# A change to a kernel

A Trainium2 kernel in raw Bass. Each change is traced through the code before it is run; then its result is given, and at the end why.

## The inputs

From the reference program:

~~~python
D_MODEL = 1024
BATCH = 1
SEQ = 1024
DEPTH = 2
HEAD_DIM = 64
RET_HEADS = 8
NSA_HEADS = 8
NSA_KV_GROUPS = 2
NSA_GROUP_SIZE = NSA_HEADS // NSA_KV_GROUPS
RET_W = RET_HEADS * HEAD_DIM
NSA_W = NSA_HEADS * HEAD_DIM
NSA_KV_W = NSA_KV_GROUPS * HEAD_DIM
N_BRANCHES = 3
EVEN_IN_W = 4 * RET_W + NSA_W + 2 * N_BRANCHES * NSA_KV_W + NSA_HEADS * N_BRANCHES
RET_CHUNK = 128
CMP_STRIDE = 16
CMP_BLOCK = 2 * CMP_STRIDE
CMP_HIDDEN = 128
SEL_BLOCK = 64
TOP_N = 8
WINDOW = 256
NSA_QBLOCK = 64
CONV_WIDTH = 3
N_GROUPS = 4
EXPERTS_PER_GROUP = 8
N_EXPERTS = N_GROUPS * EXPERTS_PER_GROUP
TOP_K_IN_GROUP = 2
D_EXPERT = 256
MOE_ROW_BLOCK = 256
N_EVEN = (DEPTH + 1) // 2
N_ODD = DEPTH // 2
RMS_EPS = 1e-6
NEG_INF = -1e30
F32 = jnp.float32
kernel_name = "hybrid_retention_nsa_shortconv_hmoe"
_drawn_inputs = setup_inputs
def setup_inputs(seed: int = 0) -> dict:
    key = jax.random.key(seed)
    k = jax.random.split(key, 24)
    nrm = lambda kk, shape, sc: jax.random.normal(kk, shape, F32) * sc
    d = HEAD_DIM
    return {
        "x": nrm(k[0], (BATCH, SEQ, D_MODEL), 1.0),
        "mix_norm_g": 1.0 + nrm(k[1], (DEPTH, D_MODEL), 0.02),
        "ffn_norm_g": 1.0 + nrm(k[2], (DEPTH, D_MODEL), 0.02),
        "ev_w_in": nrm(k[3], (N_EVEN, D_MODEL, EVEN_IN_W), D_MODEL ** -0.5),
        "ev_cmp_pe": nrm(k[4], (N_EVEN, 2, CMP_BLOCK, d), 0.1),
        "ev_w_cmp1": nrm(k[5], (N_EVEN, 2, CMP_BLOCK * d, CMP_HIDDEN), (CMP_BLOCK * d) ** -0.5),
        "ev_w_cmp2": nrm(k[6], (N_EVEN, 2, CMP_HIDDEN, d), CMP_HIDDEN ** -0.5),
        "ev_q_norm_g": 1.0 + nrm(k[7], (N_EVEN, d), 0.02),
        "ev_k_norm_g": 1.0 + nrm(k[8], (N_EVEN, N_BRANCHES, d), 0.02),
        "ev_ret_norm_g": 1.0 + nrm(k[9], (N_EVEN, d), 0.02),
        "ev_w_out": nrm(k[10], (N_EVEN, RET_W + NSA_W, D_MODEL), (RET_W + NSA_W) ** -0.5),
        "od_w_in": nrm(k[11], (N_ODD, D_MODEL, 3 * D_MODEL), D_MODEL ** -0.5),
        "od_conv_w": nrm(k[12], (N_ODD, CONV_WIDTH, D_MODEL), CONV_WIDTH ** -0.5),
        "od_conv_b": nrm(k[13], (N_ODD, D_MODEL), 0.01),
        "od_w_out": nrm(k[14], (N_ODD, D_MODEL, D_MODEL), D_MODEL ** -0.5),
        "moe_wg_group": nrm(k[15], (DEPTH, D_MODEL, N_GROUPS), D_MODEL ** -0.5),
        "moe_bg_group": nrm(k[16], (DEPTH, N_GROUPS), 0.01),
        "moe_wg_expert": nrm(k[17], (DEPTH, D_MODEL, N_EXPERTS), D_MODEL ** -0.5),
        "moe_bg_expert": nrm(k[18], (DEPTH, N_EXPERTS), 0.01),
        "moe_w_gate": nrm(k[19], (DEPTH, N_EXPERTS, D_MODEL, D_EXPERT), D_MODEL ** -0.5),
        "moe_w_up": nrm(k[20], (DEPTH, N_EXPERTS, D_MODEL, D_EXPERT), D_MODEL ** -0.5),
        "moe_w_down": nrm(k[21], (DEPTH, N_EXPERTS, D_EXPERT, D_MODEL), D_EXPERT ** -0.5),
    }
def setup_inputs(seed=0):
    import zlib
    import numpy as np
    out = dict(_drawn_inputs(seed))
    spreads = {}
    factors = {'ev_q_norm_g': 3.473, 'ev_k_norm_g': 3.525, 'od_conv_b': 3.837, 'moe_bg_group': 3.819}
    for name, (base, spread) in spreads.items():
        noise = np.random.default_rng([zlib.crc32(name.encode()), seed]).standard_normal(out[name].shape)
        drawn = base * np.exp(spread * noise) if base else spread * noise
        out[name] = __import__('jax').numpy.asarray(drawn.astype(out[name].dtype))
    for name, factor in factors.items():
        out[name] = (out[name] * factor).astype(out[name].dtype)
    return out
~~~

## The kernel

This version passes the check below. Parts that the changes do not touch are left out, as marked.

~~~python
import numpy as np
import concourse.bass as bass
from concourse import mybir
from contextlib import ExitStack
F32 = mybir.dt.float32
F32R = mybir.dt.float32r
BF16 = mybir.dt.bfloat16
I32 = mybir.dt.int32
ALU = mybir.AluOpType
ACT = mybir.ActivationFunctionType
X = mybir.AxisListType.X
ds = bass.ds
P = 128
S = 1024
D = 1024
NT = S // P
KT = D // P
HD = 64
RH = 8
NH = 8
G = 2
R = NH // G
RET_W = RH * HD
NSA_W = NH * HD
KV_W = G * HD
N_BRANCH = 3
IN_W = 4 * RET_W + NSA_W + 6 * KV_W + NH * N_BRANCH
C_NQ = 4 * RET_W
C_KC = C_NQ + NSA_W
C_VC, C_KS, C_VS, C_KW, C_VW, C_NG = (C_KC + KV_W * n for n in range(1, 7))
CMP_STRIDE = 16
CMP_HID = 128
NC_ = S // CMP_STRIDE
SEL = 64
NS = S // SEL
# ... lines 36 to 42 left out
COLS = 512
class Pool_:
    ENOUGH = 80
    used_up = []
    def __init__(self, nc, name, whole=False, clear=True):
        self.nc, self.name, self.ctx, self.used, self.whole, self.clear = nc, name, ExitStack(), [], whole, clear
        if whole:
            Pool_.used_up = []
# ... lines 51 to 59 left out
    def sb(self, name, shape, dt=F32, side=None):
        return self.ctx.enter_context(self.nc.sbuf_tensor(f"{self.name}_{name}", shape, dt, side=side))
    def sb_twice(self, name, shape, dt=F32R, side="right"):
        with self.nc.sbuf_tensor(f"{self.name}_{name}", shape, dt, side=side) as first:
            pass
        return first, self.sb(name + "_again", shape, F32, side=side)
    def ps(self, name, shape, dt=F32):
        return self.ctx.enter_context(self.nc.psum_tensor(f"{self.name}_{name}", shape, dt))
    def sem(self, name):
        self.used.append(self.nc.alloc_semaphore(f"{self.name}_{name}"))
        return self.used[-1]
    def sems(self, name, n=2):
        return [self.sem(f"{name}{j}") for j in range(n)]
def row_of(vec, n=P):
    return bass.AP(tensor=vec.tensor, offset=vec.offset, ap=[[0, n]] + [list(x) for x in vec.ap])
def warm_up(pe, bank, a, b, n=18):
    for _ in range(n):
        pe.matmul(bank, a, b, start=True, stop=True)
class Region:
    def __init__(self, m):
        self.all = m.sb("region", [P, 2 * KT * COLS])
# ... lines 81 to 90 left out
        nq, kv = NT * NSA_W, NT * 2 * KV_W
# ... lines 92 to 103 left out
    def __init__(self, m):
        self.all = m.sb("split", [P, 4 * KT * COLS], F32R, side="right")
# ... lines 106 to 119 left out
class FirstWeights:
    def __init__(self, m, w, region):
        self.w_k = w.rearrange("(k p) n -> p k n", p=P)
        self.raw = [region.block(b) for b in range(2)]
        self.loaded = m.sems("first_loaded", 4)
    def load(self, sp, b):
# ... lines 126 to 146 stand in the diff
        decay = xin[:, 0, :].rearrange("p (a b n) -> p a b n", a=2, b=PAIRS)
        q_decay = xin[:, 1, 0:RET_W].rearrange("p (b n) -> p b n", b=PAIRS)
# ... lines 149 to 151 left out
        qdT = xn[:, 1, 0:RET_W].rearrange("p (b n) -> p b n", b=PAIRS)
        y_sq = xn[:, 1, RET_W:2 * RET_W]
# ... lines 154 to 160 stand in the diff
        ps_kv = m.ps("ps_kv", [P, 2 * PAIRS, HD])
        ps = m.ps("ps", [P, BANKS, COLS])
# ... lines 163 to 171 stand in the diff
        const_loaded, chunk_loaded, gate_loaded, y_stored = (
            m.sem("const_loaded"), m.sems("chunk_loaded"), m.sems("gate_loaded"), m.sems("y_stored"))
        q_turned, T_ready, qd_ready, kd_ready, scored, decayed = (
            m.sem(n) for n in ("q_turned", "T_ready", "qd_ready", "kd_ready", "scored", "decayed"))
        kv_ready, state_ready, y_ready, y_taken, y_summed, y_rooted, silus, y_done = (
# ... lines 177 to 183 stand in the diff
            eng.wait_ge(stage_stored[q % 4], 16 * (q // 4 + 1))
        with nc.Block(no_gpsimd_drain=True) as block:
            @block.sync
# ... lines 187 to 200 stand in the diff
                for t in range(2, NT):
                    load_rows(t)
                for b in range(1, n_blocks):
# ... lines 204 to 213 stand in the diff
            def _(pool):
                def load_chunk(c):
# ... lines 216 to 218 left out
                    pool.dma_start(qkv[:, c % 2, :], out[c * P:(c + 1) * P, 0:3 * RET_W]).then_inc(chunk_loaded[c % 2], 16)
                def load_gate(c):
                    in_memory(pool, GATE, c)
                    if c >= 2:
# ... lines 223 to 229 stand in the diff
                                     (ret_gains[:], row_of(ret_gain))):
# ... lines 231 to 243 left out
                    pool.wait_ge(y_stored[s], 16 * (NT // 2))
# ... lines 245 to 259 stand in the diff
                def take_turned(t):
                    act.wait_ge(turned, t + 1)
                    act.activation(xT_hi[:, :, t * P:(t + 1) * P], ps_t[t % 2], ACT.Copy).then_inc(x_high, 1)
# ... lines 263 to 274 left out
                def take_weighed(c):
# ... lines 276 to 280 left out
                    act.activation(y[:, c % 2, :].rearrange("p (b a d) -> p a b d", a=2, d=HD), halves, ACT.Copy
                                   ).then_inc(y_taken, 1)
# ... lines 283 to 298 stand in the diff
                        store(0, t - 1)
# ... lines 300 to 312 left out
                            take_weighed(chunk)
# ... lines 314 to 329 stand in the diff
                    dve.tensor_tensor(xT_lo[:, :, at], ps_t[t % 2], xT_hi[:, :, at].bitcast(F32), ALU.subtract).then_inc(x_low, 1)
                def take(b, t):
                    q, n = b * NT + t, wide[b]
# ... lines 333 to 339 stand in the diff
                    dve.tensor_tensor(kd.rearrange("p (h d) -> p h d", d=HD),
                                      qkv[:, c % 2, RET_W:2 * RET_W].rearrange("p (h d) -> p h d", d=HD),
                                      k_decay[:].unsqueeze(2).to_broadcast([P, RH, HD]), ALU.mult).then_inc(kd_ready, 1)
# ... lines 343 to 348 left out
                def norm_weighed(c):
# ... lines 350 to 364 left out
                    dve.drain()
# ... lines 366 to 386 stand in the diff
                        dve.wait_ge(const_loaded, 16 * 5)
# ... lines 388 to 398 left out
                            norm_weighed(chunk)
# ... lines 400 to 419 stand in the diff
                    last.then_inc(multiplied, 1)
# ... lines 421 to 444 left out
                def weigh(c):
# ... lines 446 to 453 left out
                    for b in range(PAIRS):
                        for a in range(2):
                            at = slice(a * HD, (a + 1) * HD)
# ... lines 457 to 466 stand in the diff
                        turn(t + 2)
# ... lines 468 to 481 left out
    def __init__(self, m, w_gate, w_up, w_down, region):
        self.first_rows = region.rows()
        self.gu, self.down, self.xg = [region.gate_up()], [region.down()], [self.first_rows[:, e, :] for e in range(2)]
        self.gu_loaded, self.down_loaded = m.sems("gu_loaded", EXPERT_BUFFERS), m.sems("down_loaded", EXPERT_BUFFERS)
        self.piece_hi, self.piece_lo = m.sems("piece_hi", 3), m.sems("piece_lo", 3)
        self.w_gate, self.w_up, self.w_down = w_gate, w_up, w_down
# ... lines 488 to 508 left out
        for j, src in enumerate((self.w_gate, self.w_up)):
# ... lines 510 to 516 left out
    def __init__(self, m, table, xn_dram):
        self.idx = m.sb("idx", [P, NE, 2], I32)
        self.loaded = m.sem("idx_loaded")
        self.gathered = m.sems("gathered", EXPERT_BUFFERS)
        self.table = table.rearrange("(s e) c -> s e c", e=NE)
        self.xn_dram = xn_dram
# ... lines 523 to 533 left out
    HALF = KT // 2
# ... lines 535 to 537 left out
        raw = ahead.raw
# ... lines 539 to 542 left out
        w_hi, w_lo = data.split.projection()
        h = m.sb("h", [P, RS, D])
        xn = m.sb("xn", [P, 2, D])
        hT = m.sb("hT", [P, 2, KT, P])
        gains = m.sb("gains", [P, D])
        wr = m.sb("wr", [P, KT, NL])
        gains_T = m.sb("gains_T", [P, KT])
        bias = m.sb("bias", [P, NL])
        eps = m.sb("eps", [P, 1])
        ssq, root, rstd = (m.sb(n, [P, NT]) for n in ("ssq", "root", "rstd"))
# ... lines 553 to 562 left out
        small = m.sb("small", [P, 8, NT])
        top, gsum, best, second, e2, den, least = (small[:, j, :] for j in range(7))
        most_f = m.sb("most_f", [P, 1])
        ps_o = m.ps("ps_o", [P, 2, D])
        ps_t = m.ps("ps_t", [P, KT, P])
# ... lines 568 to 572 left out
        multiplied, h_ready, summed, rooted, normed = (
            m.sem(n) for n in ("multiplied", "h_ready", "summed", "rooted", "normed"))
        turned, hT_ready, logits, logits_out = (m.sem(n) for n in ("turned", "hT_ready", "logits", "logits_out"))
# ... lines 576 to 580 left out
        with nc.Block(no_gpsimd_drain=True) as block:
# ... lines 582 to 655 left out
                def high(p):
                    b, c = divmod(p, 2)
                    at = slice(c * HALF, (c + 1) * HALF)
                    act.wait_ge(raw_loaded[p], 16)
                    act.activation(w_hi[:, b, at, :], raw[b][:, at, :], ACT.Copy).then_inc(w_high, 1)
# ... lines 661 to 667 left out
                def take_turned(t):
                    act.wait_ge(turned, t + 1)
                    if t >= 2:
                        act.wait_ge(logits, t - 1)
                    act.activation(hT[:, t % 2, :, :], ps_t[:], ACT.Copy).then_inc(hT_ready, 1)
# ... lines 673 to 897 left out
    def __init__(self, m, name, src, region):
        self.src, self.rows, self.loaded = src, region.stream_rows(), m.sems(name, NT)
# ... lines 900 to 905 left out
def experts(nc, name, data, lists, slots, most, ident, following):
    U, B = 8, EXPERT_BUFFERS
    STEPS = NE // U
    with Pool_(nc, name) as m:
# ... lines 910 to 916 left out
        ps_t = m.ps("ps_t", [P, 2, 2 * P])
        ps_y = m.ps("ps_y", [P, D])
        xg, gu_loaded, down_loaded = data.xg, data.gu_loaded, data.down_loaded
        HALF = KT // 2
# ... lines 921 to 929 left out
        h_turned, h_hi_ready, h_lo_ready, y_out = (m.sem(n) for n in ("h_turned", "h_hi_ready", "h_lo_ready", "y_out"))
# ... lines 931 to 958 left out
        with nc.Block(no_gpsimd_drain=True) as block:
            @block.sync
            def _(sp):
                def load_weights(expert, u, split):
                    sp.wait_ge(piece_lo[SECOND], split)
                    data.load_gate_up(sp, expert, u % B)
                    sp.wait_ge(piece_lo[DOWN], split)
                    data.load_down(sp, expert, u % B)
# ... lines 967 to 1143 left out
            def _(dve):
# ... lines 1145 to 1186 left out
                dve.memset(data.later_rows, 0.0).then_inc(zeroed, 1)
# ... lines 1188 to 1208 stand in the diff
    with Pool_(nc, name) as m:
        raw = region.conv_weights()
        xin, x_loaded = ahead_rows.rows, ahead_rows.loaded
        place = z_places[0][:].rearrange("p k n -> p (k n)")
        xn = place[:, 0:2 * D].rearrange("p (u n) -> p u n", u=2)
        raw_0 = place[:, 2 * D:2 * D + 3 * KT * P].rearrange("p (j k n) -> p j k n", j=3, k=KT)
        ya = z_places[1][:].rearrange("p k n -> p (k n)").rearrange("p (u c n) -> p u c n", u=YA, c=2)
        xT_hi, xT_lo = m.sb("xT_hi", [P, KT, S], F32R), m.sb("xT_lo", [P, KT, S], F32R)
        w_hi = m.sb("w_hi", [P, 3, KT, P], F32R)
        w_lo = m.sb("w_lo", [P, 3, KT, P], F32R)
        taps = m.sb("taps", [P, KT, 3])
        bias = m.sb("bias", [P, KT])
        gains = m.sb("gains", [P, D])
        eps = m.sb("eps", [P, 1])
        ssq, root, rstd = (m.sb(n, [P, NT]) for n in ("ssq", "root", "rstd"))
# ... lines 1224 to 1227 left out
        ps = m.ps("ps", [P, 3, S])
        ps_t = m.ps("ps_t", [P, KT, P])
        ya_loaded = m.sems("ya_loaded", YA)
        gain_loaded, eps_ready, stored = m.sem("gain_loaded"), m.sem("eps_ready"), m.sem("stored")
        mixed, summed, rooted, normed, turned, x_high, x_low = (
            m.sem(n) for n in ("mixed", "summed", "rooted", "normed", "turned", "x_high", "x_low"))
        raw_loaded, hi_ready, lo_ready = m.sems("raw_loaded", 3), m.sems("hi_ready", 3), m.sems("lo_ready", 3)
# ... lines 1235 to 1282 left out
                def take_turned(t):
                    act.wait_ge(turned, t + 1)
                    act.activation(xT_hi[:, :, t * P:(t + 1) * P], ps_t[:], ACT.Copy).then_inc(x_high, 1)
                def high(i, j):
                    act.wait_ge(raw_loaded[j], 16 * i + 16)
                    act.wait_ge(product[j], i)
                    here = raw_0 if isinstance(i, int) and i == 0 else raw
                    act.activation(w_hi[:, j, :, :], here[:, j, :, :], ACT.Copy).then_inc(hi_ready[j], 1)
# ... lines 1291 to 1330 left out
                def rest(t):
                    at = slice(t * P, (t + 1) * P)
                    dve.wait_ge(x_high, t + 1)
                    dve.tensor_tensor(xT_lo[:, :, at], ps_t[:], xT_hi[:, :, at].bitcast(F32), ALU.subtract).then_inc(x_low, 1)
# ... lines 1335 to 1380 left out
                def turn(t):
                    pe.wait_ge(normed, t + 1)
                    pe.wait_ge(x_low, t)
                    for k in range(KT):
                        last = pe.transpose(ps_t[:, k, :], xn[:, t % 2, k * P:(k + 1) * P], cst.ident[:])
                    last.then_inc(turned, 1)
# ... lines 1387 to 1418 left out
    con = {}
# ... lines 1420 to 1434 left out
# ... lines 1435 to 1444 stand in the diff
    L = CMP_STRIDE
    BATCHES = 4
    BATCH = NT // BATCHES
# ... lines 1448 to 1465 stand in the diff
# ... lines 1466 to 1478 left out
        ps_t = bank[0:HD, 6, G * HD:G * HD + G * NC_].rearrange("p (g n) -> p g n", g=G)
        ps_v = bank[:, 5, 0:G * HD].rearrange("p (g d) -> p g d", g=G)
        ps_s = [bank[:, 3 + 2 * u:5 + 2 * u, :].rearrange("p t (h n) -> p t h n", h=NH) for u in range(2)]
# ... lines 1482 to 1492 stand in the diff
# ... lines 1493 to 1500 left out
        tiled = proj.rearrange("(t p) n -> p t n", p=P)
# ... lines 1502 to 1526 stand in the diff
                sp.dma_start(keep.gate[:], tiled[:, :, C_NG:IN_W]).then_inc(small_loaded, 16)
                sp.dma_start(keep.ext[:], con["ext"].rearrange("p (t h j) -> p t h j", t=NT, h=NH)).then_inc(ext_loaded, 16)
                sp.dma_start(keep.key_ext[HD:HD + KEY_EXT, :, :], con["key_ext"].rearrange("p (b s) -> p b s", b=2)
                             ).then_inc(rest_loaded, 16)
# ... lines 1531 to 1536 left out
            def _(pool):
# ... lines 1538 to 1549 left out
# ... lines 1550 to 1561 stand in the diff
                        act.wait_ge(rows_ext_loaded, 16)
                    if t >= 2:
                        act.wait_ge(n_turned, ROUNDS * (t - 1))
                    act.activation(qa[:, t % 2, :, HD:QR], q_rows[:, t, :, :], ACT.Copy).then_inc(rows_added, 1)
# ... lines 1566 to 1594 left out
                def take_turned(t):
                    act.wait_ge(p_turned, t + 1)
                    if t >= 2:
                        act.wait_ge(o_done, t - 1)
                    act.activation(pT[:, t % 2, :, :], ps_p[t % 2], ACT.Copy).then_inc(pT_ready, 1)
# ... lines 1600 to 1627 left out
            def _(dve):
# ... lines 1629 to 1716 left out
                dve.memset(eps[:], EPS).then_inc(eps_ready, 1)
                dve.memset(xb[HD:P, :, :, :, NC_ - 1:NC_], 0.0)
                dve.memset(keep.v_cmp[:], 0.0)
# ... lines 1720 to 1743 stand in the diff
# ... lines 1744 to 1760 left out
            def _(pe_):
# ... lines 1762 to 1814 left out
                def weigh(b):
# ... lines 1816 to 1823 left out
                    for t in tiles:
# ... lines 1825 to 1827 left out
                        for a in range(NH // 2):
# ... lines 1829 to 1844 stand in the diff
# ... lines 1845 to 2113 left out
            def _(sp):
                for b in range(2):
                    ahead.load(sp, b)
# ... lines 2117 to 2167 left out
def trunk(nc, a, con, out):
    ctx = ExitStack()
    with ctx:
        def dram(name, shape, dt=F32):
            return nc.dram_tensor(name, shape, dt).ap()
        proj = dram("proj", [S, IN_W])
        mixer = dram("mixer", [S, RET_W])
        stream = [dram(f"stream{j}", [S, D]) for j in range(3)]
        xn = dram("xn", [S, D])
        table = dram("table", [NE * CAP, 2], I32)
        slots = dram("slots", [2 * S, D])
        with Pool_(nc, "all", whole=True) as top:
            cst = Constants(top)
# ... lines 2181 to 2188 stand in the diff
            following = [NextRows(top, f"rows{layer}_loaded", stream[2 * layer], region) for layer in range(2)]
# ... lines 2190 to 2193 left out
            def route(layer, name, xT_hi, xT_lo, ahead, residual, data, lists, rows=None):
                project_and_route(nc, name, xT_hi, xT_lo, ahead, residual, stream[2 * layer], a["ffn_norm_g"][layer, :],
                                  a["moe_wg_group"][layer, :, :], a["moe_bg_group"][layer, :],
# ... lines 2197 to 2205 stand in the diff
                attended = held.sb("attended", [P, NT, NSA_W], side="right")
# ... lines 2207 to 2214 stand in the diff
# ... lines 2215 to 2221 left out
            with Pool_(nc, "odd") as held:
                lists, data = Lists(held, table, xn), expert_data(1, held, region)
                (zT_hi, zT_lo), z_places = zip(*(held.sb_twice(n, [P, KT, S]) for n in ("zT_hi", "zT_lo")))
                with Pool_(nc, "oddz") as m:
                    ahead = FirstWeights(m, a["od_w_out"][0, :, :], region)
# ... lines 2227 to 2239 left out
        rows, x_loaded = ahead_rows.rows, ahead_rows.loaded
# ... lines 2241 to 2244 left out
            def _(sp):
                for t in range(NT):
                    for c in range(2):
                        at = c * S + t * P
                        sp.dma_start(ya[:, t, c, :], slots[at:at + P, :]).then_inc(ya_loaded[t], 16)
# ... lines 2250 to 2261 left out
            def _(act):
                for t in range(NT):
                    act.wait_ge(mixed, t + 1)
                    act.dma_start(out[t * P:(t + 1) * P, :], rows[:, t, :]).then_inc(stored, 16)
                act.wait_ge(stored, 16 * NT)
class Constants:
    def __init__(self, m):
        self.ident, self.ones, self.before = (m.sb(n, [P, P]) for n in ("ident", "ones", "before"))
        self.iota, self.iota_i = m.sb("iota", [P, 64]), m.sb("iota_i", [P, 2, 64], I32)
        self.from_64 = m.sb("from_64", [P, 64])
# ... lines 2272 to 2283 left out
    con = {n: given(f"con_{n}", v) for n, v in sparse_constants(shape_constants()).items()}
# ... lines 2285 to 2288 left out
~~~

## The check

Each version is built for the chip and then run in the instruction-level simulator with its race detector on. The run must end, and the outputs must be finite and agree with the reference within bounds. A version can fail by a data race, a semaphore race, a deadlock, NaN or inf, wrong values, a read of memory that it has not written, or a refusal by the build. The simulator fills memory that was never written with NaN and refuses most reads of bytes that still belong to an earlier tile.

## Change 1, to the kernel above

~~~diff
--- before.py
+++ after.py
@@ -126,21 +126,23 @@
         for c in range(2):
             at = slice(c * (KT // 2), (c + 1) * (KT // 2))
             sp.dma_start(self.raw[b][:, at, :], self.w_k[:, at, b * COLS:(b + 1) * COLS]).then_inc(self.loaded[2 * b + c], 16)
-def project_and_retain(nc, name, src, gain, w, width, out, ret_gain, con, y_out, cst, region, ahead):
+def project_and_retain(nc, name, src, gain, w, width, out, ret_gain, con, y_out, cst, region, ahead, early):
     n_blocks = -(-width // COLS)
     wide = [min(COLS, width - b * COLS) for b in range(n_blocks)]
     HALF = KT // 2
     XS, BANKS = 3, 3
     PAIRS = RH // 2
-    VALUES, GATE, QUERIES = 2, 3, 4
+    VALUES, GATE, QUERIES, KEYS = 2, 3, 4, 5
     with Pool_(nc, name) as m:
         raw, qkv, gate = region.weights_and_chunks()
+        before_head_rows = m.sb("before_head_rows", [P, early.ROWS], side="right")
+        w_lo = m.sb("w_lo", [P, 2, KT, COLS], F32R, side="right")
+        w_hi = m.sb("w_hi", [P, 2, KT, COLS], F32R)
         xT_hi, xT_lo = m.sb("xT_hi", [P, KT, S], F32R), m.sb("xT_lo", [P, KT, S], F32R)
-        w_hi = m.sb("w_hi", [P, 2, KT, COLS], F32R)
-        w_lo = m.sb("w_lo", [P, 2, KT, COLS], F32R)
-        xin = m.sb("xin", [P, XS, D])
+        xin = before_head_rows[:, 0:XS * D].rearrange("p (u n) -> p u n", u=XS)
+        y = before_head_rows[:, XS * D:XS * D + 2 * RET_W].rearrange("p (u n) -> p u n", u=2)
         xn = m.sb("xn", [P, 2, D])
-        gains = m.sb("gains", [P, D])
+        gain_rows, gains_T = m.sb("gain_rows", [KT, P]), m.sb("gains_T", [P, KT])
         stage = m.sb("stage", [P, 4, COLS])
         eps = m.sb("eps", [P, 1])
         ssq, root, rstd = (m.sb(n, [P, NT]) for n in ("ssq", "root", "rstd"))
@@ -154,7 +156,6 @@
         k_decay, c_decay = m.sb("k_decay", [P, RH]), m.sb("c_decay", [P, PAIRS])
         ret_gains = m.sb("ret_gains", [P, HD])
         state = m.sb("state", [P, PAIRS, HD])
-        y = m.sb("y", [P, 2, RET_W])
         y_ssq, y_root, y_r = (m.sb(n, [P, RH]) for n in ("y_ssq", "y_root", "y_r"))
         ps_a = m.ps("ps_a", [P, 2, PAIRS, P])
         ps_s = m.ps("ps_s", [P, 2, PAIRS, P])
@@ -163,9 +164,10 @@
         ps_t = [t[:].rearrange("p a b n -> p (a b) n") for t in (ps_a, ps_s)]
         ps_y = ps_a[:].rearrange("p a b n -> p a (b n)")
         gain_loaded, eps_ready = m.sem("gain_loaded"), m.sem("eps_ready")
+        ident_ready, gain_turned, gain_ready = (m.sem(n) for n in ("ident_ready", "gain_turned", "gain_ready"))
         x_loaded, raw_loaded = m.sems("x_loaded", XS), m.sems("raw_loaded", 2)
-        summed, rooted, normed, turned, x_high, x_low = (
-            m.sem(n) for n in ("summed", "rooted", "normed", "turned", "x_high", "x_low"))
+        summed, rooted, turned, x_high, x_low = (
+            m.sem(n) for n in ("summed", "rooted", "turned", "x_high", "x_low"))
         hi_ready, lo_ready = m.sems("hi_ready"), m.sems("lo_ready")
         multiplied, staged = m.sem("multiplied"), m.sem("staged")
         stage_stored = m.sems("stage_stored", 4)
@@ -177,7 +179,7 @@
             m.sem(n) for n in ("kv_ready", "state_ready", "y_ready", "y_taken", "y_summed", "y_rooted", "silus", "y_done"))
         w_k = w.rearrange("(k p) n -> p k n", p=P)
         def step(b, t):
-            return divmod((b - GATE) * NT + t, 4) if b >= GATE else (None, None)
+            return divmod((b - GATE) * NT + t, 3) if GATE <= b < GATE + 3 else (None, None)
         TURN, SCORE, WEIGH = range(3)
         def in_memory(eng, b, t):
             q = b * NT + t
@@ -187,14 +189,15 @@
             def _(sp):
                 def load_rows(t):
                     if t >= XS:
-                        sp.wait_ge(normed, t - XS + 1)
+                        sp.wait_ge(turned, t - XS + 1)
+                        sp.wait_ge(summed, t - XS + 1)
                     sp.dma_start(xin[:, t % XS, :], src[t * P:(t + 1) * P, :]).then_inc(x_loaded[t % XS], 16)
                 def load_weights(b, c):
                     at, n = slice(c * HALF, (c + 1) * HALF), wide[b]
-                    sp.wait_ge(lo_ready[c], b)
+                    sp.wait_ge(lo_ready[c], b * HALF)
                     sp.dma_start(raw[:, c, :, 0:n], w_k[:, at, b * COLS:b * COLS + n]).then_inc(raw_loaded[c], 16)
                 load_rows(0)
-                sp.dma_start(gains[:], row_of(gain)).then_inc(gain_loaded, 16)
+                sp.dma_start(gain_rows[:], gain.rearrange("(k p) -> k p", p=P)).then_inc(gain_loaded, 16)
                 load_weights(0, 0)
                 load_rows(1)
                 load_weights(0, 1)
@@ -204,10 +207,21 @@
                     for c in range(2):
                         load_weights(b, c)
                 for c in range(2):
-                    sp.wait_ge(lo_ready[c], n_blocks)
+                    sp.wait_ge(lo_ready[c], n_blocks * HALF)
                 for t in range(NT):
                     in_memory(sp, QUERIES, t)
                     ahead.load_queries(sp, t)
+                sp.wait_ge(y_done, NT)
+                sp.wait_ge(y_ready, NT)
+                for t in range(NT - 4, NT):
+                    in_memory(sp, KEYS, t)
+                ahead.load_first_keys(sp)
+                early.load_small(sp)
+                sp.wait_ge(multiplied, (KEYS + 1) * NT)
+                early.load_weights(sp)
+                for t in range(NT):
+                    in_memory(sp, KEYS + 1, t)
+                    ahead.load_second_keys(sp, t)
                 for s in range(4):
                     sp.wait_ge(stage_stored[s], 16 * n_blocks * (NT // 4))
             @block.gpsimd
@@ -223,7 +237,9 @@
                         pool.wait_ge(y_done, c - 1)
                     pool.dma_start(gate[:, c % 2, :], out[c * P:(c + 1) * P, GATE * COLS:(GATE + 1) * COLS]
                                    ).then_inc(gate_loaded[c % 2], 16)
-                pool.wait_ge(normed, NT)
+                constants(pool, cst, ident_ready)
+                pool.wait_ge(turned, NT)
+                pool.wait_ge(summed, NT)
                 for dst, con_src in ((decay, con["decay"].rearrange("p (a b c) -> p a b c", a=2, b=PAIRS)),
                                      (q_decay, con["q_decay"].rearrange("p (a b) -> p a b", a=PAIRS)),
                                      (k_decay[:], con["k_decay"]), (c_decay[:], con["c_decay"]),
@@ -245,15 +261,15 @@
             @block.scalar
             def _(act):
                 def high(b, c):
-                    at, n = slice(c * HALF, (c + 1) * HALF), wide[b]
+                    n = wide[b]
                     act.wait_ge(raw_loaded[c], 16 * (b + 1))
                     if b >= 2:
                         act.wait_ge(multiplied, (b - 1) * NT)
-                    act.activation(w_hi[:, b % 2, at, 0:n], raw[:, c, :, 0:n], ACT.Copy).then_inc(hi_ready[c], 1)
+                    for k in range(HALF):
+                        act.activation(w_hi[:, b % 2, c * HALF + k, 0:n], raw[:, c, k, 0:n], ACT.Copy,
+                                       scale=gains_T[:, c * HALF + k:c * HALF + k + 1]).then_inc(hi_ready[c], 1)
                 def squares(t):
                     act.wait_ge(x_loaded[t % XS], 16 * (t // XS + 1))
-                    if t >= 2:
-                        act.wait_ge(turned, t - 1)
                     act.activation(xn[:, t % 2, :], xin[:, t % XS, :], ACT.Square, accum_out=ssq[:, t:t + 1]).then_inc(summed, 1)
                     act.wait_ge(summed, t + 1)
                     act.activation(root[:, t:t + 1], ssq[:, t:t + 1], ACT.Sqrt, bias=eps[:], scale=1.0 / D).then_inc(rooted, 1)
@@ -283,16 +299,19 @@
                     act.wait_ge(y_summed, c + 1)
                     act.activation(y_root[:], y_ssq[:], ACT.Sqrt, bias=eps[:], scale=1.0 / HD).then_inc(y_rooted, 1)
                 act.wait_ge(eps_ready, 1)
+                act.activation(root[:, 0:1], eps[:], ACT.Sqrt)
+                take_turned(0)
+                act.wait_ge(gain_ready, 1)
+                high(0, 0)
                 squares(0)
+                take_turned(1)
+                high(0, 1)
                 squares(1)
-                high(0, 0)
-                take_turned(0)
-                high(0, 1)
                 for t in range(NT):
+                    if 1 <= t < NT - 1:
+                        take_turned(t + 1)
                     if t + 2 < NT:
                         squares(t + 2)
-                    if t + 1 < NT:
-                        take_turned(t + 1)
                     if t in (3, 4):
                         high(1, t - 3)
                     if t:
@@ -314,16 +333,17 @@
             @block.vector
             def _(dve):
                 def low(b, c):
-                    at, n = slice(c * HALF, (c + 1) * HALF), wide[b]
-                    dve.wait_ge(hi_ready[c], b + 1)
-                    dve.tensor_tensor(w_lo[:, b % 2, at, 0:n], raw[:, c, :, 0:n],
-                                      w_hi[:, b % 2, at, 0:n].bitcast(F32), ALU.subtract).then_inc(lo_ready[c], 1)
-                def norm(t):
+                    n = wide[b]
+                    for k in range(HALF):
+                        at = c * HALF + k
+                        dve.wait_ge(hi_ready[c], b * HALF + k + 1)
+                        dve.scalar_tensor_tensor(w_lo[:, b % 2, at, 0:n], raw[:, c, k, 0:n], gains_T[:, at:at + 1],
+                                                 w_hi[:, b % 2, at, 0:n].bitcast(F32), ALU.mult, ALU.subtract
+                                                 ).then_inc(lo_ready[c], 1)
+                def scale(t):
                     dve.wait_ge(rooted, t + 1)
                     dve.reciprocal(rstd[:, t:t + 1], root[:, t:t + 1])
                     dve.drain()
-                    dve.scalar_tensor_tensor(xn[:, t % 2, :], xin[:, t % XS, :], rstd[:, t:t + 1], gains[:],
-                                             ALU.mult, ALU.mult).then_inc(normed, 1)
                 def rest(t):
                     at = slice(t * P, (t + 1) * P)
                     dve.wait_ge(x_high, t + 1)
@@ -333,7 +353,8 @@
                     dve.wait_ge(multiplied, q + 1)
                     if q >= 4:
                         dve.wait_ge(stage_stored[q % 4], 16 * (q // 4))
-                    dve.tensor_copy(stage[:, q % 4, 0:n], ps[:, q % BANKS, 0:n]).then_inc(staged, 1)
+                    dve.tensor_scalar(stage[:, q % 4, 0:n], ps[:, q % BANKS, 0:n], rstd[:, t:t + 1], None, ALU.mult
+                                      ).then_inc(staged, 1)
                 def decay_chunk(c):
                     dve.wait_ge(chunk_loaded[c % 2], 16 * (c // 2 + 1))
                     dve.wait_ge(kv_ready, c)
@@ -366,21 +387,21 @@
                     dve.tensor_tensor(y[:, c % 2, :], y[:, c % 2, :], gate[:, c % 2, :], ALU.mult).then_inc(y_done, 1)
                 dve.memset(eps[:], EPS).then_inc(eps_ready, 1)
                 dve.memset(state[:], 0.0).then_inc(state_ready, 1)
-                dve.wait_ge(gain_loaded, 16)
-                norm(0)
-                norm(1)
+                dve.wait_ge(gain_turned, 1)
+                dve.tensor_copy(gains_T[:], ps[:, 0, 0:KT]).then_inc(gain_ready, 1)
+                rest(0)
                 low(0, 0)
-                rest(0)
+                rest(1)
                 low(0, 1)
+                scale(0)
                 for t in range(NT):
-                    if t + 2 < NT:
-                        norm(t + 2)
-                    if t + 1 < NT:
+                    if 1 <= t < NT - 1:
                         rest(t + 1)
                     if t in (3, 4):
                         low(1, t - 3)
                     if t:
                         take(0, t - 1)
+                        scale(t)
                 take(0, NT - 1)
                 for b in range(1, n_blocks):
                     if b == GATE:
@@ -400,20 +421,32 @@
             @block.tensor
             def _(pe):
                 def turn(t):
-                    pe.wait_ge(normed, t + 1)
+                    pe.wait_ge(x_loaded[t % XS], 16 * (t // XS + 1))
                     if t >= 2:
                         pe.wait_ge(x_low, t - 1)
                     for k in range(KT):
-                        last = pe.transpose(ps_t[t % 2][:, k, :], xn[:, t % 2, k * P:(k + 1) * P], cst.ident[:])
+                        last = pe.transpose(ps_t[t % 2][:, k, :], xin[:, t % XS, k * P:(k + 1) * P], cst.ident[:])
                     last.then_inc(turned, 1)
+                def first_product(c):
+                    pe.wait_ge(x_high, 1)
+                    for j, (a, w_part) in enumerate(((xT_hi, w_hi), (xT_lo, w_hi), (xT_hi, w_lo))):
+                        if j == 1:
+                            pe.wait_ge(x_low, 1)
+                        for k in range(c * HALF, (c + 1) * HALF):
+                            if j != 1:
+                                pe.wait_ge((hi_ready if j == 0 else lo_ready)[c], k - c * HALF + 1)
+                            last = pe.matmul(ps[:, 0, 0:COLS], a[:, k, 0:P], w_part[:, 0, k, 0:COLS],
+                                             start=(k == 0 and j == 0), stop=(k == KT - 1 and j == 2))
+                    if c == 1:
+                        last.then_inc(multiplied, 1)
                 def product(b, t):
                     q, n = b * NT + t, wide[b]
                     if q >= BANKS:
                         pe.wait_ge(staged, q - BANKS + 1)
                     at = slice(t * P, (t + 1) * P)
                     for k in range(KT):
-                        if t == 0 and k % HALF == 0:
-                            pe.wait_ge(lo_ready[k // HALF], b + 1)
+                        if t == 0:
+                            pe.wait_ge(lo_ready[k // HALF], b * HALF + k % HALF + 1)
                         for j, (a, w_part) in enumerate(((xT_hi, w_hi), (xT_hi, w_lo), (xT_lo, w_hi))):
                             last = pe.matmul(ps[:, q % BANKS, 0:n], a[:, k, at], w_part[:, b % 2, k, 0:n],
                                              start=(k == 0 and j == 0), stop=(k == KT - 1 and j == 2))
@@ -457,10 +490,17 @@
                             last = pe.matmul(ps_y[:, a, b * HD:(b + 1) * HD], qdT[at, b, :], state[at, b, :],
                                              start=False, stop=(b == PAIRS - 1), skip_group_check=True)
                     last.then_inc(y_ready, 1)
-                warm_up(pe, ps[:, BANKS - 1, 0:P], cst.ident[:], cst.ident[:], 24)
+                pe.wait_ge(ident_ready, 1)
+                pe.wait_ge(gain_loaded, 16)
+                pe.transpose(ps[:, 0, 0:KT], gain_rows[:], cst.ident[0:KT, 0:KT]).then_inc(gain_turned, 1)
+                pe.wait_ge(gain_ready, 1)
                 turn(0)
+                warm_up(pe, ps[:, BANKS - 1, 0:P], cst.ident[:], cst.ident[:], 12)
+                first_product(0)
                 turn(1)
-                for t in range(NT):
+                first_product(1)
+                turn(2)
+                for t in range(1, NT):
                     pe.wait_ge(x_low, t + 1)
                     product(0, t)
                     if t + 2 < NT:
@@ -1188,21 +1228,20 @@
                 rounds(dve, start, step, lambda last: hidden(*last))
                 dve.drain()
                 dve.memset(done[:], 0.0).then_inc(finished, 1)
-def constants(nc, cst, block):
-    @block.gpsimd
-    def _(pool):
-        pool.memset(cst.ident[:], 0.0)
-        pool.memset(cst.ones[:], 1.0)
-        pool.iota(cst.iota_i[:, 0, :], pattern=[[1, 64]], base=0, channel_multiplier=0)
-        pool.iota(cst.iota_i[:, 1, :], pattern=[[1, 64]], base=-64, channel_multiplier=0)
-        pool.drain()
-        pool.affine_select(out=cst.ident[:], in_=cst.ident[:], compare_op=ALU.not_equal, fill=1.0, base=0,
-                           pattern=[[-1, P]], channel_multiplier=1)
-        pool.affine_select(out=cst.before[:], in_=cst.ones[:], compare_op=ALU.is_gt, fill=0.0, base=0,
-                           pattern=[[1, P]], channel_multiplier=-1)
-        pool.tensor_copy(cst.iota[:], cst.iota_i[:, 0, :])
-        pool.tensor_copy(cst.from_64[:], cst.iota_i[:, 1, :])
-        pool.drain()
+def constants(pool, cst, ident_ready):
+    pool.memset(cst.ident[:], 0.0)
+    pool.memset(cst.ones[:], 1.0)
+    pool.drain()
+    pool.affine_select(out=cst.ident[:], in_=cst.ident[:], compare_op=ALU.not_equal, fill=1.0, base=0,
+                       pattern=[[-1, P]], channel_multiplier=1).then_inc(ident_ready, 1)
+    pool.affine_select(out=cst.before[:], in_=cst.ones[:], compare_op=ALU.is_gt, fill=0.0, base=0,
+                       pattern=[[1, P]], channel_multiplier=-1)
+    pool.iota(cst.iota_i[:, 0, :], pattern=[[1, 64]], base=0, channel_multiplier=0)
+    pool.iota(cst.iota_i[:, 1, :], pattern=[[1, 64]], base=-64, channel_multiplier=0)
+    pool.drain()
+    pool.tensor_copy(cst.iota[:], cst.iota_i[:, 0, :])
+    pool.tensor_copy(cst.from_64[:], cst.iota_i[:, 1, :])
+    pool.drain()
 def mix_and_conv(nc, name, ahead_rows, slots, gates, gain, mix_out, cst, w, conv_w, conv_b, zT_hi, zT_lo, z_places, ahead, region):
     PARTS = (1, 2, 0)
     YA = 4
@@ -1435,10 +1474,54 @@
 class HeadRows:
     def __init__(self, m, proj, region):
         self.proj, self.loaded = proj, m.sems("head_rows_loaded", NT)
+        self.first_keys_loaded, self.kvc_loaded = m.sem("first_keys_loaded"), m.sems("kvc_loaded")
         self.nq, self.kv, self.kvc = region.head_rows()
+        self.tiled = proj.rearrange("(t p) n -> p t n", p=P)
+    def load_first_keys(self, sp):
+        sp.dma_start(self.kvc[:, 0, :, :], self.tiled[:, :, C_KC:C_VC]).then_inc(self.kvc_loaded[0], 16)
+        sp.dma_start(self.kv[:, :, 0:KV_W], self.tiled[:, :, C_KS:C_VS]).then_inc(self.first_keys_loaded, 16)
+        sp.dma_start(self.kvc[:, 1, :, :], self.tiled[:, :, C_VC:C_KS]).then_inc(self.kvc_loaded[1], 16)
+    def load_second_keys(self, sp, t):
+        sp.dma_start(self.kv[:, t, KV_W:2 * KV_W], self.proj[t * P:(t + 1) * P, C_KW:C_VW]).then_inc(self.loaded[t], 16)
     def load_queries(self, sp, t):
         sp.dma_start(self.nq[:, t, :], self.proj[t * P:(t + 1) * P, C_NQ:C_KC]).then_inc(self.loaded[t], 16)
-def prepare_attention(nc, name, proj, q_gain, k_gains, pe, w1, w2, cst, con, keep, ahead):
+class HeadWeights:
+    ROWS = NT * NSA_W
+    def __init__(self, m, q_gain, k_gains, pe, w1, w2, q_rows):
+        self.q_gain, self.k_gains, self.pe, self.w1, self.w2, self.q_rows_src = q_gain, k_gains, pe, w1, w2, q_rows
+        with m.nc.sbuf_tensor("head_small", [P, self.ROWS], F32, side="right") as small:
+            with m.nc.sbuf_tensor("head_w1", [P, 2, CMP_STRIDE, CMP_HID], F32, side="right") as self.w1s:
+                pass
+        n = NT * NH * (NS + 1)
+        self.q_rows = small[:, 0:n].rearrange("p (t h j) -> p t h j", t=NT, h=NH)
+        self.peT = small[:, n:n + 2 * CMP_STRIDE].rearrange("p (j l) -> p j l", j=2)
+        n += 2 * CMP_STRIDE
+        self.w2s = small[:, n:n + 2 * HD].rearrange("p (j d) -> p j d", j=2)
+        n += 2 * HD
+        self.gains = small[0:HD, n:n + 4]
+        self.gains_loaded, self.rows_ext_loaded, self.pe_loaded, self.w2_loaded = (
+            m.sem(n) for n in ("head_gains_loaded", "head_rows_ext_loaded", "head_pe_loaded", "head_w2_loaded"))
+        self.w1_loaded = m.sems("head_w1_loaded")
+    def load_small(self, sp):
+        L = CMP_STRIDE
+        sp.dma_start(self.q_rows, self.q_rows_src.rearrange("p (t h j) -> p t h j", t=NT, h=NH)).then_inc(self.rows_ext_loaded, 16)
+        sp.dma_start(self.gains[:, 0:1], self.q_gain.rearrange("(d b) -> d b", b=1),
+                     allow_slow_non_contiguous=True).then_inc(self.gains_loaded, 16)
+        sp.dma_start(self.gains[:, 1:4], self.k_gains.rearrange("b d -> d b"), allow_slow_non_contiguous=True
+                     ).then_inc(self.gains_loaded, 16)
+        for j in range(2):
+            for a in range(2):
+                sp.dma_start(self.peT[a * HD:(a + 1) * HD, j, :], self.pe[j, a * L:(a + 1) * L, :].rearrange("l d -> d l"),
+                             allow_slow_non_contiguous=True).then_inc(self.pe_loaded, 16)
+        sp.dma_start(self.w2s, self.w2.rearrange("j p d -> p j d")).then_inc(self.w2_loaded, 16)
+    def load_weights(self, sp):
+        L = CMP_STRIDE
+        for j in range(2):
+            for a in range(2):
+                sp.dma_start(self.w1s[a * HD:(a + 1) * HD, j, :, :],
+                             self.w1[j, a * L * HD:(a + 1) * L * HD, :].rearrange("(l d) n -> d l n", d=HD)
+                             ).then_inc(self.w1_loaded[j], 16)
+def prepare_attention(nc, name, proj, cst, con, keep, ahead, early):
     NK = 2 * G
     ROUND = 4
     ROUNDS = (NH + NK) // ROUND
@@ -1448,18 +1531,15 @@
     N = BATCH * NH
     with Pool_(nc, name) as m:
         nq, kv, kvc = ahead.nq, ahead.kv, ahead.kvc
-        gains = m.sb("gains", [HD, 4])
+        m.sb("w1s", [P, 2, L, CMP_HID], side="right")
+        w1s, w2s, peT, gains, q_rows = early.w1s, early.w2s, early.peT, early.gains, early.q_rows
         n_sq = m.sb("n_sq", [P, 2, NSA_W + 2 * KV_W])
         n_ssq, n_root, n_r = (m.sb(n, [P, 2, NH + NK]) for n in ("n_ssq", "n_root", "n_r"))
         qa = m.sb("qa", [P, 2, NH, QR])
         ka = m.sb("ka", [P, 2, NK, HD])
-        q_rows = m.sb("q_rows", [P, NT, NH, NS + 1])
         masks_f = m.sb("masks_f", [P, 4 * P])
         eps = m.sb("eps", [P, 1])
         xb = m.sb("xb", [P, 2, L, G, NC_])
-        peT = m.sb("peT", [P, 2, L])
-        w1s = m.sb("w1s", [P, 2, L, CMP_HID])
-        w2s = m.sb("w2s", [P, 2, HD])
         hid = m.sb("hid", [P, 2, G, 2, NC_])
         kc = m.sb("kc", [NC_, G, HD])
         ksq = m.sb("ksq", [NC_, G, HD])
@@ -1482,11 +1562,10 @@
         ps_p = [bank[:, u, :].rearrange("p (a n) -> p a n", a=NH // 2) for u in range(2)]
         ps_o = [bank[:, u, :] for u in (2, 7)]
         rows_loaded = ahead.loaded
-        keys_loaded, gains_loaded, rows_ext_loaded, mask_loaded = (
-            m.sem(n) for n in ("keys_loaded", "gains_loaded", "rows_ext_loaded", "mask_loaded"))
-        kvc_loaded, w1_loaded = m.sems("kvc_loaded"), m.sems("w1_loaded")
-        pe_loaded, w2_loaded, small_loaded, ext_loaded, rest_loaded = (
-            m.sem(n) for n in ("pe_loaded", "w2_loaded", "small_loaded", "ext_loaded", "rest_loaded"))
+        gains_loaded, rows_ext_loaded, pe_loaded, w2_loaded, w1_loaded, kvc_loaded = (
+            early.gains_loaded, early.rows_ext_loaded, early.pe_loaded, early.w2_loaded, early.w1_loaded, ahead.kvc_loaded)
+        mask_loaded, small_loaded, ext_loaded, rest_loaded = (
+            m.sem(n) for n in ("mask_loaded", "small_loaded", "ext_loaded", "rest_loaded"))
         eps_ready, gains_ready, masks_ready, n_squared, n_summed, n_rooted, rows_added, n_ready = (
             m.sem(n) for n in ("eps_ready", "gains_ready", "masks_ready", "n_squared", "n_summed", "n_rooted", "rows_added",
                                "n_ready"))
@@ -1502,25 +1581,6 @@
         with nc.Block(no_gpsimd_drain=True) as block:
             @block.sync
             def _(sp):
-                for j, (a, b) in enumerate(((C_KS, C_VS), (C_KW, C_VW))):
-                    sp.dma_start(kv[:, :, j * KV_W:(j + 1) * KV_W], tiled[:, :, a:b]).then_inc(keys_loaded, 16)
-                sp.dma_start(q_rows[:], con["q_rows"].rearrange("p (t h j) -> p t h j", t=NT, h=NH)).then_inc(rows_ext_loaded, 16)
-                sp.dma_start(kvc[:, 0, :, :], tiled[:, :, C_KC:C_VC]).then_inc(kvc_loaded[0], 16)
-                sp.dma_start(gains[:, 0:1], q_gain.rearrange("(d b) -> d b", b=1),
-                             allow_slow_non_contiguous=True).then_inc(gains_loaded, 16)
-                sp.dma_start(gains[:, 1:4], k_gains.rearrange("b d -> d b"), allow_slow_non_contiguous=True
-                             ).then_inc(gains_loaded, 16)
-                for j in range(2):
-                    for a in range(2):
-                        sp.dma_start(peT[a * HD:(a + 1) * HD, j, :], pe[j, a * L:(a + 1) * L, :].rearrange("l d -> d l"),
-                                     allow_slow_non_contiguous=True).then_inc(pe_loaded, 16)
-                sp.dma_start(kvc[:, 1, :, :], tiled[:, :, C_VC:C_KS]).then_inc(kvc_loaded[1], 16)
-                for j in range(2):
-                    for a in range(2):
-                        sp.dma_start(w1s[a * HD:(a + 1) * HD, j, :, :],
-                                     w1[j, a * L * HD:(a + 1) * L * HD, :].rearrange("(l d) n -> d l n", d=HD)
-                                     ).then_inc(w1_loaded[j], 16)
-                sp.dma_start(w2s[:], w2.rearrange("j p d -> p j d")).then_inc(w2_loaded, 16)
                 for g in range(G):
                     sp.dma_start(keep.kcT[HD:QR, g, :], con["cmp_rows"]).then_inc(small_loaded, 16)
                 sp.dma_start(keep.forced[:], con["forced"].rearrange("p (t j) -> p t j", t=NT)).then_inc(small_loaded, 16)
@@ -1550,12 +1610,12 @@
             @block.scalar
             def _(act):
                 def squares(t):
-                    act.wait_ge(rows_loaded[t], 16)
+                    act.wait_ge(rows_loaded[t], 32)
                     if t >= 2:
                         act.wait_ge(n_summed, t - 1)
                     act.activation(n_sq[:, t % 2, 0:NSA_W], nq[:, t, :], ACT.Square)
                     if t == 0:
-                        act.wait_ge(keys_loaded, 32)
+                        act.wait_ge(ahead.first_keys_loaded, 16)
                     act.activation(n_sq[:, t % 2, NSA_W:NSA_W + 2 * KV_W], kv[:, t, :], ACT.Square).then_inc(n_squared, 1)
                 def roots(t):
                     if t == 0:
@@ -1720,24 +1780,21 @@
                 dve.wait_ge(gains_loaded, 32)
                 dve.tensor_scalar(gains[:, 1:4], gains[:, 1:4], gains[:, 0:1], HD ** -0.5, ALU.mult, ALU.mult
                                   ).then_inc(gains_ready, 1)
+                dve.wait_ge(pe_loaded, 16 * 4)
                 sums(0)
                 sums(1)
                 apply(0)
-                dve.wait_ge(pe_loaded, 16 * 4)
+                add_places(0, 0)
                 for t in range(NT):
                     if t + 2 < NT:
                         sums(t + 2)
                     if t + 1 < NT:
                         apply(t + 1)
-                    if t == 1:
-                        add_places(0, 1)
-                    if t == 2:
-                        add_places(1, 1)
                     if t == 6:
                         norm_compressed()
                     take(t)
-                    if t < 2:
-                        add_places(t, 0)
+                    if t < 3:
+                        add_places(*((0, 1), (1, 0), (1, 1))[t])
                     if t == 5:
                         sum_compressed()
                     if t == 6:
@@ -1829,16 +1886,16 @@
                             last = pe_.matmul(ps_o[t % 2][:, a * P:(a + 1) * P], pT[:, t % 2, a, :], keep.v_cmp[:, 2 * a // R, :],
                                               start=True, stop=True)
                         last.then_inc(o_done, 1)
+                turn_rows(0, 0)
                 for t in range(NT):
                     turn_heads(t)
                     if t == 0:
-                        turn_rows(0, 0)
+                        turn_rows(0, 1)
                     if t == 1:
-                        turn_rows(0, 1)
                         turn_rows(1, 0)
+                        hide(0)
                     if t == 2:
                         turn_rows(1, 1)
-                        hide(0)
                     if t == 3:
                         hide(1)
                     if t == 5:
@@ -2181,8 +2238,6 @@
             gates = top.sb("gates", [P, 2 * NT])
             most = top.sb("most", [P, 1], I32)
             region = Region(top)
-            with nc.Block() as block:
-                constants(nc, cst, block)
             def expert_data(layer, m, region):
                 return ExpertData(m, a["moe_w_gate"][layer, :, :, :], a["moe_w_up"][layer, :, :, :],
                                   a["moe_w_down"][layer, :, :, :], region)
@@ -2197,9 +2252,11 @@
                                   a["moe_wg_expert"][layer, :, :], a["moe_bg_expert"][layer, :], xn, table, gates, most, cst,
                                   data, lists, rows)
             head_rows = HeadRows(top, proj, region)
+            early = HeadWeights(top, a["ev_q_norm_g"][0, :], a["ev_k_norm_g"][0, :, :], a["ev_cmp_pe"][0, :, :, :],
+                                a["ev_w_cmp1"][0, :, :, :], a["ev_w_cmp2"][0, :, :, :], con["q_rows"])
             with Pool_(nc, "in") as m:
                 project_and_retain(nc, "in0", a["x"][0, :, :], a["mix_norm_g"][0, :], a["ev_w_in"][0, :, :], IN_W, proj,
-                                   a["ev_ret_norm_g"][0, :], con, mixer, cst, region, head_rows)
+                                   a["ev_ret_norm_g"][0, :], con, mixer, cst, region, head_rows, early)
             with Pool_(nc, "even") as held:
                 lists, data = Lists(held, table, xn), expert_data(0, held, region)
                 ahead = FirstWeights(held, a["ev_w_out"][0, :, :], region)
@@ -2207,8 +2264,7 @@
                 with Pool_(nc, "mixed"):
                     with Pool_(nc, "mix0") as m:
                         keep = Kept(m, attended)
-                        prepare_attention(nc, "prep", proj, a["ev_q_norm_g"][0, :], a["ev_k_norm_g"][0, :, :], a["ev_cmp_pe"][0, :, :, :],
-                                          a["ev_w_cmp1"][0, :, :, :], a["ev_w_cmp2"][0, :, :, :], cst, con, keep, head_rows)
+                        prepare_attention(nc, "prep", proj, cst, con, keep, head_rows, early)
                         sparse_attend(nc, "att", cst, keep, ahead)
                     retained = held.sb("retained", [P, NT, RET_W], side="right")
                     x_parts, x_places = zip(*(held.sb_twice(n, [P, 2, KT, P]) for n in ("x_hi", "x_lo")))
~~~

### Trace

1. Hunks in order.
- Allocation: `before_head_rows` (4096 fp32, right) holds `xin` (3072) and `y` (1024). `w_lo` moves right. `gain_rows` and `gains_T` replace `gains`.
- Semaphores: `normed` goes; `ident_ready`, `gain_turned`, `gain_ready` arrive.
- `step` divides by 3 over three blocks.
- SP: row, weight and end waits change; key, small and w1 loads are added.
- Pool builds the constants.
- ACT/DVE: the split is per k with gain scale, the norm disappears, and `take` scales by `rstd`.
- PE: `turn` reads `xin`, and `first_product` is new.
- `HeadRows`/`HeadWeights` add early loads, those of `HeadWeights` through closed handles.
- `prepare_attention`: loads leave, `rows_loaded` waits for 32, and `add_places`, `turn_rows`, `hide` are reordered.
- `trunk`: the constants block is removed.

2. Space and PSUM. `xin`, `y` and `gains` were 3072+1024+1024 = 5120 floats. Now there are 4096+128+8, so it shrinks. Banks: `ps_a` 2, `ps_s` 2, `ps_kv` 1, `ps` 3, which makes 8 as before.

3. Who makes `ident` before PE reads it? Pool does memset, `drain`, then `affine_select(...).then_inc(ident_ready, 1)`. PE starts with `wait_ge(ident_ready, 1)`. `before` reads `ones` after the same drain. The iota copies follow a second drain. No printed ACT or DVE line of this block reads `cst`.

4. Gain path. `gain_rows` is [8,128], and the transpose with an 8x8 identity gives [128,8] in `ps[:, 0, 0:KT]`. DVE waits for `gain_turned` and copies. PE waits for `gain_ready` before bank 0 is written again. ACT waits for it before `high(0, 0)`. Is DVE's own pointer read of `gains_T` stale? The Trainium skill warns that the drain gap does not protect a same-engine read-after-write. Here `low(0,0)` waits for `hi_ready[0]`, raised by ACT after `gain_ready`, so a semaphore chain covers it. `rstd` has `dve.drain()` after the reciprocal.

5. Startup order.
- PE: turn(0), warm-up in bank 2, first_product(0), turn(1), first_product(1), turn(2).
- ACT: take_turned(0), high(0,0), squares(0), take_turned(1), high(0,1), squares(1).
- DVE: rest(0), low(0,0), rest(1), low(0,1), scale(0).

first_product(0) needs x_high 1, hi 1..4, x_low 1, lo 1..4, all reachable. turn(1) then frees ACT and DVE for half 1. At c=1, lo_ready[1] 1..4 follows rest(1). `start` occurs only at k=0, j=0 and `stop` at k=7, j=2. All 24 terms are present. The transposes between go to `ps_s`, another bank.

6. Middle trip. PE t=2 does product(0,2) (x_low 3), then turn(4), which needs x_low 3 and x_loaded[1] = 32. SP's load_rows(4) needs turned 2 and summed 2. High(1,0) at ACT t=3 needs weights queued behind load_rows(7), hence turned 5 and summed 5. turn(4) occurs at PE t=2 and squares(4) at ACT t=2. No cycle. PE t=3 asks for staged 1, which DVE gives at its t=1.
Last trip: DVE t=7 does take(0,6) and scale(7), then take(0,7). ACT's take_turned ends with tile 7 at t=6.

7. Overwrites. `xin` is read by PE and ACT only; SP waits on `turned` and `summed`. Pool waits for both at 8 before the decay constants. `xn` is written only by ACT squares, each followed by `wait_ge(summed, t + 1)`, so the removed `turned` wait guards nothing. DVE's reuse of `xn` follows rooted 8. The dummy Sqrt writes `root[:, 0:1]`, overwritten later on ACT behind `act.wait_ge(summed, t + 1)` at t=0, which waits for a Square issued on ACT after the dummy, with no reader between. `raw` reload waits for lo b*4, and each low piece follows its high piece.

8. Weight counts. The first tile of block b waits for b*4+k%4+1, last block 6 at 28. SP's end wait is 7*4 = 28. `high` for b>=2 still waits for (b-1)*8 products.

9. `step`: blocks 3, 4, 5 give 24 steps, 8 chunks of 3 phases. Chunk 1 weighs at step 5 and gate tile 1 is product step 1. The last weigh is step 23. The lines that dispatch phases are left out; `TURN, SCORE, WEIGH = range(3)` names only three.

10. Do early key loads read finished columns? C_KC=2560, C_VC=2688, C_KS=2816, C_VS=2944, C_KW=3072: the first three loads lie in block 5. Waiting for q=44..47 gives 192 on all four sems. A slot is refilled only after its store, so one store per semaphore is in flight and all older ones landed. KW is in block 6, awaited tile by tile. The destinations alias `qkv` and `gate`; y_done 8 and y_ready 8 cover the DVE and PE readers, and ACT's silu precedes y_done.

11. `load_small` covers 1088+32+128+4 = 1252 floats, over `decay` and part of `q_decay`/neighbours, after y_done and y_ready. It does not reach `y` at 3072, which may still be storing. Where is `w1s`? With right-side tensors stacked downward, it is the 4096 floats just below `small`. `w_lo` is 8192 there, so `w1s` is `w_lo[:, 1]`. Block 5 uses index 1, block 6 index 0. `wait_ge(multiplied, 48)` closes block 5. Upward stacking would hit index 0, but placement from the far end is what "right" beside left tensors implies; allocator lines are not printed.

12. During preparation, `attended` (4096, right) lies over `small`, and the dummy `w1s` reserves the next 4096. Could `attended` be written before `q_rows` tile 7 is read? Compressed outputs depend on `norm_compressed` at t=6 and on PE work queued after `turn_heads`; `w2s` is consumed before `v_cmp` exists. The exact write lines are left out, a residual risk. Closed handles are already used this way in `sb_twice`.

13. `rows_loaded[t]` receives 16+16 and is waited at 32, which only both full DMAs reach. The full count means landed. `first_keys_loaded` 16 and `kvc_loaded` have single or separate DMAs.

14. Reordering. PE and DVE keep (0,0),(0,1),(1,0),(1,1). `hide(0)` at PE t=1 needs (0,1), done at DVE end of t=0 after take(0), whose heads PE turned at t=0. `hide(1)` at t=3 needs (1,1), end of DVE t=2. No cycle in printed lines. `pe_loaded` precedes the first add. The interior bank choices are not visible.

15. Operands: Copy with a [P,1] scale, `scalar_tensor_tensor` with all-SBUF inputs at partition 0, and `tensor_scalar` with one PSUM input are legal. (raw*g)-w_hi is the right remainder, and `rstd` commutes with the row product.

16. No fault follows. The riskiest access is the early `w1s` load over `w_lo[:, 1]`, closed by `sp.wait_ge(multiplied, (KEYS + 1) * NT)`; next is `small` under `attended`. The forecast is a pass, with doubt left for unprinted placement and bank lines.

Verdict before the run: it passes the check (chance of passing: 77 in 100).

### Result

The version passed the check. It also gave the right result on a Trainium2 chip.

## Why change 1 passed

A near version deadlocked:

~~~text
DeadlockException: Deadlock detected!
simulate(): machine quiescent with 59 timeline(s) still parked — deadlock:
  core 0 I-1131: parked on SemWait { wait: SyncWait { sync_type: semaphore, id: 149, ant_name: Some("in0_hi_ready1"), wait_mode: sem_ge_imm, wait_value: Some(1), wait_reg: None }, receive_overhead_ns: 29 }
  core 0 I-1157: parked on De
~~~

From that version to this one:

~~~diff
--- before.py
+++ after.py
@@ -428,16 +428,16 @@
                         last = pe.transpose(ps_t[t % 2][:, k, :], xin[:, t % XS, k * P:(k + 1) * P], cst.ident[:])
                     last.then_inc(turned, 1)
-                def first_product():
+                def first_product(c):
                     pe.wait_ge(x_high, 1)
-                    for c in range(2):
-                        for j, (a, w_part) in enumerate(((xT_hi, w_hi), (xT_lo, w_hi), (xT_hi, w_lo))):
-                            if j == 1:
-                                pe.wait_ge(x_low, 1)
-                            for k in range(c * HALF, (c + 1) * HALF):
-                                if j != 1:
-                                    pe.wait_ge((hi_ready if j == 0 else lo_ready)[c], k - c * HALF + 1)
-                                last = pe.matmul(ps[:, 0, 0:COLS], a[:, k, 0:P], w_part[:, 0, k, 0:COLS],
-                                                 start=(k == 0 and j == 0), stop=(k == KT - 1 and j == 2))
-                    last.then_inc(multiplied, 1)
+                    for j, (a, w_part) in enumerate(((xT_hi, w_hi), (xT_lo, w_hi), (xT_hi, w_lo))):
+                        if j == 1:
+                            pe.wait_ge(x_low, 1)
+                        for k in range(c * HALF, (c + 1) * HALF):
+                            if j != 1:
+                                pe.wait_ge((hi_ready if j == 0 else lo_ready)[c], k - c * HALF + 1)
+                            last = pe.matmul(ps[:, 0, 0:COLS], a[:, k, 0:P], w_part[:, 0, k, 0:COLS],
+                                             start=(k == 0 and j == 0), stop=(k == KT - 1 and j == 2))
+                    if c == 1:
+                        last.then_inc(multiplied, 1)
                 def product(b, t):
                     q, n = b * NT + t, wide[b]
@@ -497,6 +497,7 @@
                 turn(0)
                 warm_up(pe, ps[:, BANKS - 1, 0:P], cst.ident[:], cst.ident[:], 12)
-                first_product()
+                first_product(0)
                 turn(1)
+                first_product(1)
                 turn(2)
                 for t in range(1, NT):
~~~

The riskiest place is start-up on three engines. ACT issues `take_turned(0)`, `high(0, 0)`, `squares(0)`, `take_turned(1)`, `high(0, 1)`. `take_turned(1)` holds at `act.wait_ge(turned, t + 1)`, value 2, which only PE's `turn(1)` supplies. So no `hi_ready[1]` increment can come before `turn(1)`. DVE likewise has `rest(1)`, which needs `x_high` 2, before `low(0, 1)`.

This version issues `first_product(0)`, `turn(1)`, `first_product(1)`. The first half needs only `x_high` 1, `x_low` 1 and four increments each of `hi_ready[0]` and `lo_ready[0]`, all issued before either engine needs tile 1. Then `turn(1)` releases the second half.

The near version ran both halves inside one `first_product()` before `turn(1)`. At c=1, j=0, k=4 PE waits for `hi_ready[1]` at 4-4+1 = 1, matching the message's `in0_hi_ready1`, `wait_value: Some(1)`. I-1131 is likely this PE wait: DVE's own wait for 1 stands behind `rest(1)`. The I-1157 line is cut off.

The cycle follows from the code and in-order issue; the message confirms the wait. Splitting the product keeps one accumulation group: start at k=0, j=0, stop at k=7, j=2, with `turn(1)` writing `ps_s`, not `ps`.

The trace in hindsight. The forecast was right. Step 5 decided it: "turn(1) then frees ACT and DVE for half 1" is exactly the edge that the near version lacked, and its counts recompute, 24 matmuls included. Step 16 ranked the `w1s` load as riskiest instead.

Step 7 is false in "`xn` is written only by ACT squares": `qdT` and `y_sq` are views of `xn[:, 1]` for the retention phase. Its next words on DVE's reuse partly concede this; the row-phase conclusion stands. Its "`xin` is read by PE and ACT only" likewise holds for the row phase alone: `decay` and `q_decay` are views of `xin`, loaded for the retention phase.

Steps 11, 12 and 14 rested on left-out placement, `attended` write and bank lines. The passing simulator run and the correct chip run leave no failure there in those runs, but do not prove the assumed right-side layout or that every order is safe.

To carry over. When start-up work is reordered across in-order engine queues, list each engine's first calls and check that no wait on one stands ahead of the call that releases its producer; here the second half-product must follow `turn(1)`.
